# A change to a kernel

A Trainium2 kernel in raw Bass. Each change is traced through the code before it is run; then its result is given, and at the end why.

## The inputs

From the reference program:

~~~python
D_MODEL = 1024
BATCH = 1
SEQ = 256
DEPTH = 1
CHUNK = 64
N_HEADS_A = 4
HEAD_DIM_A = 64
WIDTH_A = N_HEADS_A * 2 * HEAD_DIM_A
Q_BLOCK = 128
N_HEADS_B = 8
HEAD_DIM_B = 64
WIDTH_B = N_HEADS_B * HEAD_DIM_B
N_PREV_CHUNKS = 8
REL_CLIP = 128
IN_COLS = 3 * WIDTH_A + 3 * WIDTH_B + 2 * D_MODEL
N_EXPERTS = 32
TOP_K = 4
D_FF = 1024
SWIGLU_ALPHA = 1.702
SWIGLU_LIMIT = 7.0
EXPERT_BLOCK = 128
DEEPNORM_ALPHA = (2 * DEPTH) ** 0.25
DEEPNORM_BETA = (8 * DEPTH) ** -0.25
LN_EPS = 1e-5
DEPTH_2 = 2
CONV_DIM = D_MODEL // 2
CONV_WIDTH = 3
HG_HEADS = 4
HG_DK = 128
HG_DV = (D_MODEL // 2) // HG_HEADS
HG_FDIM = HG_HEADS * HG_DK
HG_WIDTH = HG_HEADS * HG_DV
SB_HEADS = 16
SB_HEAD_DIM = D_MODEL // SB_HEADS
SB_WIDTH = SB_HEADS * SB_HEAD_DIM
D_FF_2 = 4 * D_MODEL
N_EVEN = (DEPTH_2 + 1) // 2
N_ODD = DEPTH_2 // 2
AB_IN = 3 * CONV_DIM + 2 * HG_FDIM + 2 * HG_WIDTH
AB_MIX = CONV_DIM + HG_WIDTH
EPS = 1e-6
_drawn_inputs = setup_inputs
def setup_inputs(seed=0):
    out = dict(first_inputs(seed))
    for name, value in second_inputs(seed + 1).items():
        if name != "x":
            out[name + "_2"] = value
    return out
def setup_inputs(seed=0):
    import zlib
    import numpy as np
    out = dict(_drawn_inputs(seed))
    spreads = {}
    factors = {'b_gate': 8.0,
     'lambda_q1': 24.707,
     'lambda_k1': 3.845,
     'lambda_q2': 4.682,
     'lambda_k2': 6.963,
     'subln_w': 5.234,
     'rel_bias': 8.0,
     'w_branch_b': 2.9,
     'b_router': 8.0,
     'b_exp_in': 8.0,
     'b_exp_out': 8.0,
     'norm_mix_2': 4.687,
     'norm_mlp_2': 23.16,
     'hg_norm_2': 64.0,
     'lb_logits_2': 7.597,
     'q_norm_2': 200.0,
     'k_norm_2': 200.0,
     'w_qkv_2': 8.0,
     'w_out_c_2': 8.0}
    for name, (base, spread) in spreads.items():
        noise = np.random.default_rng([zlib.crc32(name.encode()), seed]).standard_normal(out[name].shape)
        drawn = base * np.exp(spread * noise) if base else spread * noise
        out[name] = __import__('jax').numpy.asarray(drawn.astype(out[name].dtype))
    for name, factor in factors.items():
        out[name] = (out[name] * factor).astype(out[name].dtype)
    return out
~~~

## The kernel

This version passes the check below. Parts that the changes do not touch are left out, as marked.

~~~python
import math
from contextlib import ExitStack
import concourse.bass as bass
import concourse.mybir as mybir
F32 = mybir.dt.float32
F32R = mybir.dt.float32r
I32 = mybir.dt.int32
ALU = mybir.AluOpType
ACT = mybir.ActivationFunctionType
AX = mybir.AxisListType.X
ds = bass.ds
P = 128
D = 1024
S = 256
TT = S // P
KT = D // P
COLS = 512
CK = 4
RING = 4
# ... lines 20 to 31 left out
E = 32
TOPK = 4
CAP = 64
PASSES = S // CAP
class Core:
    def __init__(self, nc, ctx, dram):
        self.nc, self.ctx, self.dram = nc, ctx, dram
# ... lines 39 to 41 left out
    def sb(self, name, shape, dt=F32, ctx=None):
        return (ctx or self.ctx).enter_context(self.nc.sbuf_tensor(name, shape, dt))
    def sem(self, name):
        return self.ctx.enter_context(self.nc.semaphore(name))
# ... lines 46 to 49 left out
        self.used = c.sem(name + "used")
# ... lines 51 to 60 left out
    c.choice = c.sb("choice", [P, TT, 2, CAP], ctx=c.moe)
    c.slot_number = c.sb("slot_number", [P, SLOTS], ctx=c.moe)
# ... lines 63 to 76 left out
    c.items = Items(c)
def make_split(c, name, ctx):
    c.wh = c.sb("wh" + name, [P, RING, CK, COLS], F32R, ctx=ctx)
    c.wl = c.sb("wl" + name, [P, RING, CK, COLS], F32R, ctx=ctx)
def rows_cols(matrix, row, col):
    return matrix[ds(row, CK * P), ds(col, COLS)].rearrange("(k p) n -> p k n", p=P)
def make(nc, ctx, dram):
    c = Core(nc, ctx, dram)
    c.ident = c.sb("ident", [P, P])
    c.raw = c.sb("raw", [P, RING, CK, COLS])
    with ExitStack() as early:
        c.xth = c.sb("xth", [P, KT, S], F32R, ctx=early)
        c.xtl = c.sb("xtl", [P, KT, S], F32R, ctx=early)
# ... lines 90 to 92 left out
    c.mv = c.sb("mv", [P, TT, 2])
    c.rv = c.sb("rv", [P, TT])
    c.rs = c.sb("rs", [P, TT])
    c.spill = c.sb("spill", [1, PASSES * E + 1], I32)
    c.psum = ctx.enter_context(nc.psum_tensor("banks", [P, 8, COLS], F32))
    c.bank = [c.psum[:, b, :] for b in range(8)]
# ... lines 99 to 101 left out
    c.used = c.sem("used")
    c.rv_ready = c.sem("rv_ready")
    c.rs_ready = c.sem("rs_ready")
    c.turned = c.sem("turned")
    c.xh_ready = c.sem("xh_ready")
    c.xl_ready = c.sem("xl_ready")
# ... lines 108 to 121 left out
def load_chunk(c, sp, n, slot, src, whole=False):
# ... lines 123 to 146 left out
def multiply_rows(c, pe, n, slot, k0, banks, first, last, xh=None, xl=None, long=False, turn=None):
    xh, xl = xh or c.xth, xl or c.xtl
    pe.wait_ge(c.low_ready, n + 1)
    for k in range(CK):
        if turn is not None and k % 2 == 0:
            pe.wait_ge(c.xl_ready, turn + (k0 + k) // 2 + 1)
        for m in range(len(banks)):
            toks = slice(m * P, m * P + P)
            for j, (x, w) in enumerate(((xh, c.wh), (xh, c.wl), (xl, c.wh))):
                mm = pe.matmul(banks[m][:, :], x[:, k0 + k, toks], w[:, slot, k],
                               start=first and k == 0 and j == 0, stop=last and k == CK - 1 and j == 2,
                               skip_group_check=long)
    mm.then_inc(c.used, 1)
def multiply_tile(c, pe, n, slot, k0, bank, m, first, done):
    pe.wait_ge(c.low_ready, n + 1)
    toks = slice(m * P, m * P + P)
    for k in range(CK):
        for j, (x, w) in enumerate(((c.xth, c.wh), (c.xth, c.wl), (c.xtl, c.wh))):
            mm = pe.matmul(bank[:, :], x[:, k0 + k, toks], w[:, slot, k], start=first and k == 0 and j == 0,
                           stop=k == CK - 1 and j == 2, skip_group_check=True)
    mm.then_inc(done, 1)
def multiply_cols(c, pe, n, slot, k0, banks, first, last, xh=None, xl=None, turn=None):
# ... lines 169 to 181 left out
def linked(c, dve, ins):
    c.chain += 1
    ins.then_inc(c.vec_step, 1)
    dve.wait_ge(c.vec_step, c.chain)
# ... lines 186 to 199 left out
        last = dve.scalar_tensor_tensor(x[:, m], x[:, m], c.mv[:, m, 0:1], gain, ALU.subtract, ALU.mult)
# ... lines 201 to 203 left out
        last = dve.scalar_tensor_tensor(x[:, m], x[:, m], c.rs[:, m:m + 1], shift, ALU.mult, ALU.add)
# ... lines 205 to 212 left out
def turn_columns_pe(c, pe, x, at, banks, kt=4):
# ... lines 214 to 219 left out
def turn_act(c, act, v, banks, kt=KT, at=0):
    for b in range(kt // 2):
        act.wait_ge(c.turned, v + b + 1)
        act.activation(c.xth[:, at + 2 * b:at + 2 * b + 2, :], banks[b][:, :].rearrange("p (k s) -> p k s", k=2),
                       ACT.Copy).then_inc(c.xh_ready, 1)
def turn_dve(c, dve, v, banks, kt=KT, at=0):
    for b in range(kt // 2):
        dve.wait_ge(c.xh_ready, v + b + 1)
        part = slice(at + 2 * b, at + 2 * b + 2)
        dve.tensor_tensor(c.xtl[:, part, :], banks[b][:, :].rearrange("p (k s) -> p k s", k=2),
                          c.xth[:, part, :].bitcast(F32), ALU.subtract).then_inc(c.xl_ready, 1)
def turned_all(c, pe, v, kt=KT):
    pe.wait_ge(c.xl_ready, v + kt // 2)
# ... lines 233 to 238 left out
        self.layer, self.first, self.count, self.bank = layer, first, count, bank
        self.chunks = PANEL * count
        self.W = c.chunk
        c.parts += 1
        self.stored = 16 * c.parts
        self.number = c.parts
        self.sums = sums
        self.rows = rows
# ... lines 247 to 254 left out
GROUP = 32
# ... lines 256 to 261 left out
def keep_busy(c, pe, bank, count):
    for _ in range(count):
        pe.matmul(bank[:, 0:P], c.ident[:, :], c.ident[:, :], start=True, stop=True, skip_group_check=True)
# ... lines 265 to 267 left out
        mm = pe.matmul(c.bank[part.bank][k * GROUP:k * GROUP + GROUP, :],
                       c.silu[:, h * CK + k, PANELS - 1 - p:PANELS - 1 - p + GROUP],
                       rows[:, k], start=j == part.given and (k > 0 or part.given == 0),
                       stop=j == part.chunks - 1, skip_group_check=True)
# ... lines 272 to 314 left out
    W = c.chunk
    panels = 10
    after = panels * 2
    w_in = d["w_in"][0]
    c.qka = c.sb("qka", [P, 2, 4, S], ctx=c.mix)
    c.at = c.sb("at", [P, 2, 512], ctx=c.mix)
# ... lines 321 to 340 left out
    normed = c.sem("normed")
# ... lines 342 to 581 left out
def phase_attend(c):
# ... lines 583 to 598 left out
    block = c.block
    with ExitStack() as local:
# ... lines 601 to 603 left out
        at = c.at
# ... lines 605 to 612 left out
        W, after = part.W, part.chunks - GIVEN
# ... lines 614 to 623 left out
        def _(pe):
# ... lines 625 to 644 left out
            def mix(u):
# ... lines 646 to 649 left out
                for j in range(1 if u < diff else 2):
                    for k in range(TT):
# ... lines 652 to 655 left out
                        else:
                            v0 = (2 * h + j) * 64
                            mm = pe.matmul(c.bank[6][:, j * 64:j * 64 + 64], wt, c.vb[:, k, v0:v0 + 64],
# ... lines 659 to 716 left out
        def _(dve):
# ... lines 718 to 763 left out
            for u in range(units + 2):
# ... lines 765 to 768 left out
                if u == units + 1:
                    dve.sem_inc(c.low_ready, after)
# ... lines 771 to 789 left out
    c.pick = c.sb("pick", [P, TT, E], ctx=c.moe)
    c.weight = c.sb("weight", [P, TT, E], ctx=c.moe)
    c.place = c.sb("place", [P, TT, PASSES, E], ctx=c.moe)
    c.place_of = c.place[:, :, :, :].rearrange("p m b e -> p m (b e)")
def phase_merge(c):
    nc, d = c.nc, c.dram
    W = c.chunk
    after = 8
    w_out = d["w_out"][0]
    st, it = c.moe_ring, c.items
    bias_loaded = c.sem("moe_bias_loaded")
    bias_turned = c.sem("moe_bias_turned")
    ln_loaded = c.sem("ln1_loaded")
    merged = c.sem("merged")
    added = c.sem("added")
# ... lines 805 to 814 stand in the diff
    first = c.first_part
    with ExitStack() as local:
# ... lines 817 to 827 stand in the diff
        number = c.sb("number", [P, E], ctx=local)
        lg = c.sb("lg", [P, TT, E], ctx=local)
        top = c.sb("top", [P, TT, 8], ctx=local)
        index = c.sb("index", [P, TT, 8], mybir.dt.uint32, ctx=local)
        indexf = c.sb("indexf", [P, TT, 8], ctx=local)
        gate = c.sb("gate", [P, TT, TOPK], ctx=local)
# ... lines 834 to 839 stand in the diff
            def expert(n):
# ... lines 841 to 854 left out
            for j in range(2):
# ... lines 856 to 862 stand in the diff
            pool.wait_ge(c.folded, 1)
            pool.memset(ones[:, :], 1.0).then_inc(tri_step, 1)
            pool.wait_ge(tri_step, 1)
            pool.affine_select(out=before[:, :], in_=ones[:, :], compare_op=ALU.is_gt, fill=0.0, base=0,
                               pattern=[[1, P]], channel_multiplier=-1).then_inc(tri_step, 1)
# ... lines 868 to 874 stand in the diff
            for n in range(AHEAD, 4):
                split_high(c, act, W + n, (W + n) // RING + 1, n % RING)
            for j, name in enumerate(("ln1_g", "ln1_b")):
                act.dma_start(norm[:, j, :], d[name][0].partition_broadcast(P)).then_inc(ln_loaded, 16)
            act.dma_start(wr[:, :, :], d["w_router"][0].rearrange("(k p) e -> p k e", p=P)).then_inc(ln_loaded, 16)
            act.dma_start(br[:, :], d["b_router"][0].partition_broadcast(P)).then_inc(ln_loaded, 16)
            split_high(c, act, W + 4, (W + 4) // RING + 1, 4 % RING)
# ... lines 882 to 902 stand in the diff
        def _(dve):
# ... lines 904 to 922 left out
            for m in range(TT):
                if m == 0:
                    dve.wait_ge(half_used, 1)
# ... lines 926 to 928 left out
                linked(c, dve, gated(mg[:, m, COLS:D], m, c.bank[6 + m][:, :], slice(COLS, D)))
                dve.tensor_tensor(mg[:, m, COLS:D], mg[:, m, COLS:D], gb[:, m, :], ALU.add).then_inc(merged, 1)
            split_low(c, dve, W + 5, 5 % RING)
# ... lines 932 to 940 stand in the diff
                                                        c.bank[(4, 0)[h] + m][:, :], ALU.mult, ALU.add))
                return dve.bn_stats(c.stats[:, m, h, :], c.x[:, m, cols])
            def stats(m):
# ... lines 944 to 1013 stand in the diff
                                         ALU.is_gt)
# ... lines 1015 to 1021 stand in the diff
            multiply_rows(c, pe, W + 2, 2 % RING, 0, c.bank[0:2], True, True)
            pe.wait_ge(c.mod_kept, 1)
            multiply_tile(c, pe, W + 3, 3 % RING, 0, c.bank[6], 0, True, half_used)
# ... lines 1025 to 1027 left out
            turned_all(c, pe, 8, 4)
            multiply_rows(c, pe, W + 4, 4 % RING, CK, c.bank[4:6], True, False, long=True)
            pe.wait_ge(merged, 4)
# ... lines 1031 to 1076 stand in the diff
FRONT = 2
HALF = 64
FF = 1024
def first_rows(w, k):
# ... lines 1081 to 1086 stand in the diff
            return c.sem("item_" + signal)
        self.chosen = sem("chosen")
        self.gathered = sem("gathered")
        self.low_rows = sem("low_rows")
        self.high_rows = sem("high_rows")
# ... lines 1092 to 1096 left out
        self.turned = sem("turned")
# ... lines 1098 to 1100 left out
        self.y_kept = sem("y_kept")
        self.combined = sem("combined")
# ... lines 1103 to 1114 stand in the diff
                              c.weight[:, m, ds(expert, 1)], ALU.is_equal, ALU.mult)
    x.then_inc(it.weighed, 1)
def gather_pe(c, pe, it, n, par, count):
    pe.wait_ge(it.chosen, n + 1)
    wide = count * CAP
    for g in range(2):
        bank = c.bank[hid_banks(c, par) + g]
        for k in range(CK):
            kk = g * CK + k
            rows = slice(kk // 2 * 2 * P + kk % 2, kk // 2 * 2 * P + kk % 2 + 2 * P - 1, 2)
            for m in range(TT):
                mm = pe.matmul(bank[:, k * wide:k * wide + wide], c.x[:, m, rows],
                               c.choice[:, m, 0:count, :].rearrange("p a s -> p (a s)"),
                               start=m == 0, stop=m == TT - 1)
        mm.then_inc(it.gathered, 1)
def keep_low_act(c, act, it, n, par, count):
    wide = count * CAP
    act.wait_ge(it.gathered, n * 2 + 1)
    act.copy(c.xs[:, 0:CK, 0:wide], c.bank[hid_banks(c, par)][:, 0:CK * wide].rearrange("p (k s) -> p k s", k=CK)
             ).then_inc(it.low_rows, 1)
def keep_high_dve(c, dve, it, n, par, count):
    wide = count * CAP
    dve.wait_ge(it.gathered, n * 2 + 2)
    dve.tensor_copy(c.xs[:, CK:KT, 0:wide],
                    c.bank[hid_banks(c, par) + 1][:, 0:CK * wide].rearrange("p (k s) -> p k s", k=CK)
                    ).then_inc(it.high_rows, 1)
def rows_ready(pe, it, n):
    pe.wait_ge(it.low_rows, n + 1)
    pe.wait_ge(it.high_rows, n + 1)
# ... lines 1144 to 1148 left out
def keep_back_act(c, act, it, seq, par):
    act.wait_ge(it.back_turned, seq + 1)
    act.wait_ge(it.combined, seq + 1)
    act.copy(c.back[:, :], c.bank[hid_banks(c, par) + 1][:, 0:S]).then_inc(it.back_kept, 1)
def first_layer_pe(c, st, pe, k, slot, laps, par, own):
    pe.wait_ge(st.arrived[slot], laps)
    for r in range(2):
        for pn in range(2):
            for half in range(2):
                at = r * 2 * FF + half * FF + pn * COLS
                mm = pe.matmul(c.bank[hid_banks(c, par) + pn][half * HALF:half * HALF + HALF, :],
                               c.xs[:, 2 * k + r, own * CAP:own * CAP + CAP], st.slots[slot][:, at:at + COLS], start=k == 0 and r == 0,
                               stop=k == FIRST - 1 and r == 1, skip_group_check=True)
    mm.then_inc(st.used, 1)
def second_layer_pe(c, st, pe, j, slot, laps, par, halves=None):
    pe.wait_ge(st.arrived[slot], laps)
    for r in range(4):
        if halves is not None and r == 2:
            pe.wait_ge(halves, 16 * (E * ITEM // EXPERT_SLOTS + 1))
        for half in range(2):
            at = r * D + half * COLS
            mm = pe.matmul(c.bank[hid_banks(c, par)][half * HALF:half * HALF + HALF, :], c.acts[:, 4 * j + r, :],
                           st.slots[slot][:, at:at + COLS], start=j == 0 and r == 0, stop=j == SECONDS - 1 and r == 3,
                           skip_group_check=True)
    mm.then_inc(st.used, 1)
def turn_hidden_pe(c, pe, it, seq, par):
    pe.wait_ge(it.gate_kept, seq + 1)
    pe.wait_ge(it.up_kept, seq + 1)
    for q in range(KT):
        pn, at = q // CK, q % CK
        t = pe.transpose(c.bank[hid_banks(c, par) + pn][:, q % CK * P:q % CK * P + P],
                         c.hid[:, pn, at::CK], c.ident[:, :])
    t.then_inc(it.turned, 1)
def combine_pe(c, pe, it, seq, par, tile_done=None):
    pe.wait_ge(it.y_kept, seq + 1)
    pe.wait_ge(it.back_kept, seq + 1)
    for m in range(TT):
        if m and tile_done is not None:
            mm.then_inc(tile_done, 1)
        for half in range(2):
            rows = slice(half * HALF, half * HALF + HALF)
            mm = pe.matmul(c.bank[2 * m + half], c.back[rows, m * P:m * P + P], c.y[rows, :],
# ... lines 1191 to 1203 left out
def keep_y_act(c, st, act, it, seq, par, used):
    act.wait_ge(st.used, used)
    act.wait_ge(it.combined, seq + 1)
    act.copy(c.y[:, :], c.bank[hid_banks(c, par)]).then_inc(it.y_kept, 1)
def swiglu_dve(c, st, dve, it, seq, par, expert, free):
# ... lines 1209 to 1215 left out
    turned = c.psum[:, b0:b0 + 2, :].rearrange("p b (j x) -> p (b j) x", j=CK)
    def bias(at):
        return c.bias_in[:, ds(expert * 16 + at, 8)].unsqueeze(2).to_broadcast([P, 8, CAP])
    dve.wait_ge(it.turned, seq + 2)
# ... lines 1220 to 1233 left out
CYCLE = 10
# ... lines 1235 to 1244 left out
def phase_experts(c):
    nc, d = c.nc, c.dram
    W = c.chunk
    w1, w2 = d["w_exp_in"][0], d["w_exp_out"][0]
    st, it = c.moe_ring, c.items
    moe_loaded = c.sem("moe_loaded")
    weight_turned = c.sem("weight_turned")
    weight_kept = c.sem("weight_kept")
    c.xs = c.sb("xs", [P, KT, 2 * CAP], ctx=c.exp)
# ... lines 1254 to 1268 left out
    def turns(eng, body):
        with eng.Fori(0, E // CYCLE) as i:
            for u in range(CYCLE):
                body(i * CYCLE + u, i, u, True, True)
    ahead, last = E - 2, E - 1
    first_of_last = used(ahead, FIRST - 1)
# ... lines 1275 to 1281 stand in the diff
    c.last_half = st.arrived[(E * ITEM) % EXPERT_SLOTS]
    def load_spill(eng, name):
# ... lines 1284 to 1293 stand in the diff
                        continue
                    sp.wait_ge(st.used, used(seq, j) - EXPERT_SLOTS)
                    e = seq + 1 if layer == 1 else seq
                    w = (w1 if layer == 1 else w2)[ds(e, 1)].rearrange("a r c -> (a r) c")
                    rows = (first_rows if layer == 1 else second_rows)(w, which)
                    if isinstance(seq, int) and seq == last and j == SECONDS - 1:
# ... lines 1300 to 1302 left out
                        sp.dma_start(st.slots[slot(u, j)][:, 2 * D:4 * D], rows[:, 2 * D:4 * D]
                                     ).then_inc(c.last_half, 16)
                    else:
# ... lines 1306 to 1311 stand in the diff
            for u in range(E % CYCLE):
                seq = E // CYCLE * CYCLE + u
# ... lines 1314 to 1327 stand in the diff
                if par and more:
                    keep_low_act(c, act, it, pair(lap, u + 1), 1 - par, 2)
# ... lines 1330 to 1339 left out
            keep_back_act(c, act, it, last, 1)
# ... lines 1341 to 1350 stand in the diff
                if par and more:
                    keep_high_dve(c, dve, it, pair(lap, u + 1), 1 - par, 2)
                swiglu_dve(c, st, dve, it, seq, par, seq, seq * ITEM + (FIRST - ITEM + FRONT + SECONDS))
                if more:
                    dve.wait_ge(it.back_turned, seq + 1)
# ... lines 1356 to 1362 stand in the diff
            dve.wait_ge(it.back_turned, ahead + 1)
# ... lines 1364 to 1366 left out
        @block.tensor
# ... lines 1368 to 1381 stand in the diff
                for h in range(2):
                    pe.matmul(c.bank[2 * m + h], weight_t[:, m * P:m * P + P], bias_out[h],
# ... lines 1384 to 1389 left out
            def turn(seq, lap, u, more, later):
# ... lines 1391 to 1396 left out
                for j, (layer, which) in enumerate(order_of(more)):
# ... lines 1398 to 1401 left out
                    else:
                        if which == 0:
# ... lines 1404 to 1409 stand in the diff
            for k in range(FIRST):
# ... lines 1411 to 1426 left out
def spill_bodies(c):
# ... lines 1428 to 1430 left out
    it = c.items
    def items(eng, name, body):
        count = eng.alloc_register("spill_seq_" + name)
        eng.reg_mov(count, E)
        with eng.If(c.any_spill[name]):
# ... lines 1436 to 1443 left out
            if name == "pe":
                eng.transpose(c.bank[5][:, 0:P], c.ident[:, :], c.ident[:, :]).then_inc(c.moe_summed, 1)
# ... lines 1446 to 1451 left out
            eng.wait_ge(it.combined, E + 1)
# ... lines 1453 to 1459 stand in the diff
        def body(seq, item, e):
# ... lines 1461 to 1466 left out
    def spill_act(act):
# ... lines 1468 to 1473 left out
        items(act, "act", body)
# ... lines 1475 to 1481 stand in the diff
            keep_up_dve(c, st, dve, it, seq, 0, used(seq, FIRST))
            swiglu_dve(c, st, dve, it, seq, 0, e, used(seq, 0))
        items(dve, "dve", body)
    def spill_pe(pe):
        pe.sem_inc(st.used, SPILL_SLOTS)
# ... lines 1487 to 1512 left out
def modulate_act(c, act, v, banks, layer, j, parts=range(KT // 2)):
    shift = mod_cols(c, layer, 3 * j)
    for b in parts:
        act.wait_ge(c.turned, v + b + 1)
# ... lines 1517 to 1519 left out
        h.then_inc(c.xh_ready, 1)
def halve_dve(c, dve, v, parts=range(KT // 2)):
    for b in parts:
        part = slice(2 * b, 2 * b + 2)
        dve.wait_ge(c.xh_ready, v + b + 1)
        linked(c, dve, dve.tensor_copy(c.xth[:, part, :], c.ht[:, part, :]))
        dve.tensor_tensor(c.xtl[:, part, :], c.ht[:, part, :], c.xth[:, part, :].bitcast(F32), ALU.subtract
                          ).then_inc(c.xl_ready, 1)
def turned_half(pe, c, v, h):
    pe.wait_ge(c.xl_ready, v + 2 * h + 2)
FIRST_RMS = 5
def make_second(c):
    c.gate = c.sb("gate_rows", [P, 2, D], ctx=c.two)
    c.diag = c.sb("diag", [P, TT, P], ctx=c.two)
    c.ht = c.sb("ht", [P, KT, S], ctx=c.two)
    c.gain_cols = c.sb("gain_cols", [P, KT], ctx=c.two)
    c.ss = c.sb("ss2", [P, TT], ctx=c.two)
    c.half_ss = c.sb("half_ss", [P, 2, TT], ctx=c.two)
    c.first_ss = c.sb("first_ss", [P, TT], ctx=c.two)
    c.x_ready = c.sem("x_ready")
    c.squared = c.sem("squared")
    c.h_ready = c.sem("h2_ready")
    c.tile_used = c.sem("tile_used")
    c.tiles = 0
# ... lines 1544 to 1555 left out
def root_tile_act(c, act, v, m):
    act.wait_ge(c.rv_ready, v + 1)
    act.activation(c.rs[:, m:m + 1], c.rv[:, m:m + 1], ACT.Sqrt).then_inc(c.rs_ready, 1)
# ... lines 1559 to 1626 left out
    c.kk = [c.sb("kk0", [P, HG, S], ctx=cm), c.sb("kk1", [P, HG, S], ctx=cm)]
# ... lines 1628 to 1686 left out
    W = c.chunk
# ... lines 1688 to 1690 left out
        at = 2 - p % 2 * 2
# ... lines 1692 to 1725 left out
    part.W = c.chunk + 2 * panels
# ... lines 1727 to 1731 left out
    block = c.block
# ... lines 1733 to 1921 left out
    W = c.chunk + PANEL * SCAN_MOD - BEFORE
# ... lines 1923 to 1930 left out
    block = c.block
    with ExitStack() as local:
        qq, kk, key = c.qq, c.kk, c.key
# ... lines 1934 to 2071 left out
        last = dve.tensor_tensor(c.x[:, m, 0:COLS], c.x[:, m, 0:COLS], c.h[:, m, 0:COLS], ALU.add)
# ... lines 2073 to 2120 left out
    W = c.chunk
# ... lines 2122 to 2125 left out
    block = c.block
# ... lines 2127 to 2236 left out
SD = D // SB
def phase_qkv(c):
    nc, d = c.nc, c.dram
    W = c.chunk
# ... lines 2241 to 2245 left out
    normed = c.sem("head_normed")
# ... lines 2247 to 2254 left out
    c.ones = c.sb("ones_sb", [P, S], ctx=cm)
    block = c.block
# ... lines 2257 to 2345 left out
def phase_stick(c):
    nc, d = c.nc, c.dram
    W = c.chunk + PANEL * STICK_MOD
# ... lines 2349 to 2359 left out
    block = c.block
    with ExitStack() as local:
# ... lines 2362 to 2365 left out
        at = c.sb("weights_t", [P, 2, 512], ctx=local)
# ... lines 2367 to 2379 left out
        def _(pe):
# ... lines 2381 to 2398 left out
            def mix(u):
# ... lines 2400 to 2402 left out
                for j in range(2):
                    for k in range(u % 2 + 1):
                        v0 = (u // 2 * 2 + j) * SD
                        mm = pe.matmul(c.bank[6][:, j * SD:j * SD + SD],
# ... lines 2407 to 2533 left out
def program(nc, dram, out):
    with ExitStack() as ctx:
        c = make(nc, ctx, dram)
        c.moe = ExitStack()
# ... lines 2538 to 2556 stand in the diff
                    make_mlp(c)
# ... lines 2558 to 2578 left out
~~~

## The check

Each version is built for the chip and then run in the instruction-level simulator with its race detector on. The run must end, and the outputs must be finite and agree with the reference within bounds. A version can fail by a data race, a semaphore race, a deadlock, NaN or inf, wrong values, a read of memory that it has not written, or a refusal by the build. The simulator fills memory that was never written with NaN and refuses most reads of bytes that still belong to an earlier tile. The race detector takes semaphore waits and drains, with what follows from them, as order. Queue order serves between TensorE's matmuls and transposes, except in the row-tile case below; on another engine it does not order a compute instruction's write after an earlier compute instruction's read, whatever the distance. It also counts as data races, when nothing orders them, two engines on one PSUM bank and 32-partition quadrant, reads included; two matmuls from different row tiles of one tiling mode into one bank and quadrant; and two Pool instructions in which different Q7 cores both read or both write the same 16 partitions, the cores being counted from each operand's start partition. A wait on an engine's compute instruction covers its earlier compute instructions. Most reads of SBUF or PSUM bytes last written under another tensor's name are refused, padding included.

## Change 1, to the kernel above

~~~diff
--- before.py
+++ after.py
@@ -805,10 +805,10 @@
     h_ready = c.sem("h_ready")
     logits_done = c.sem("logits_done")
     logits_kept = c.sem("logits_kept")
-    router_split = c.sem("router_split")
     top_step = c.sem("top_step")
-    picked = c.sem("picked")
+    routed = c.routed = c.sem("routed")
     ranked = c.sem("ranked")
+    c.logits_done = logits_done
     tri_step = c.sem("tri_step")
     block = c.block
     half_used = c.sem("half_used")
@@ -817,11 +817,10 @@
         mg = c.o
         gb = c.at
         norm = c.qka[:, :, :, :].rearrange("p j h s -> p j (h s)")
-        bias_rows = c.o[:, 0, 0:CK * P]
+        c.xs = c.qka[:, 0].rearrange("p h s -> p (h s)").rearrange("p (k s) -> p k s", s=2 * CAP)
+        bias_rows = c.at[:, 0, :]
+        ht = c.o[:, :, :].rearrange("p m (k s) -> p (m k) s", s=S)
         wr = c.sb("wr", [P, KT, E], ctx=local)
-        wrh = c.sb("wrh", [P, KT, E], F32R, ctx=local)
-        wrl = c.sb("wrl", [P, KT, E], F32R, ctx=local)
-        lt = c.sb("logits_t", [E, S], ctx=local)
         br = c.sb("br", [P, E], ctx=local)
         before = c.sb("before", [P, P], ctx=local)
         ones = c.sb("ones", [P, P], ctx=local)
@@ -834,6 +833,7 @@
         gsum = c.sb("gsum", [P, TT], ctx=local)
         hit = c.sb("hit", [P, TT, TOPK, E], ctx=local)
         spillf = c.sb("spillf", [1, PASSES * E + 1], ctx=local)
+        turned_banks = 6, 2
         c.chunk += after
         @block.sync
         def _(sp):
@@ -856,7 +856,6 @@
                 sp.wait_ge(c.used, W + after - RING + 2 * j + 2)
                 expert(3 + 2 * j)
                 expert(4 + 2 * j)
-            sp.wait_ge(logits_done, 1)
             expert(9)
         @block.gpsimd
         def _(pool):
@@ -868,7 +867,7 @@
             pool.wait_ge(tri_step, 2)
             pool.iota(number[:, :], pattern=[[1, E]], base=0, channel_multiplier=0,
                       allow_small_or_imprecise_dtypes=True).then_inc(tri_step, 1)
-            pool.iota(c.slot_number[:, :], pattern=[[0, 2], [1, CAP]], base=0, channel_multiplier=0,
+            pool.iota(c.slot_number[:, :], pattern=[[0, 2], [1, CAP]], base=1, channel_multiplier=0,
                       allow_small_or_imprecise_dtypes=True).then_inc(tri_step, 1)
         @block.scalar
         def _(act):
@@ -882,21 +881,23 @@
             turn_act(c, act, 8, c.bank[2:4], 4, 4)
             for n in range(4 + 1, 4 + AHEAD):
                 split_high(c, act, W + n, (W + n) // RING + 1, n % RING)
-            act.wait_ge(ln_loaded, 64)
-            act.activation(wrh[:, :, :], wr[:, :, :], ACT.Copy).then_inc(router_split, 1)
             turn_act(c, act, 10, c.bank[6:8], 4, 0)
             act.dma_start(bias_rows, d["b_exp_in"][0].rearrange("e (j f) -> (e j) f", f=CK * P)
                           ).then_inc(bias_loaded, 16)
             for n in range(4 + AHEAD, after):
                 split_high(c, act, W + n, (W + n) // RING + 1, n % RING)
-            for m in range(TT):
-                root_tile_act(c, act, 1 + m, m)
+            def keep_turned(m):
+                for g in range(2):
+                    act.wait_ge(c.turned, 12 + 2 * m + g + 1)
+                    act.copy(ht[:, g * CK:g * CK + CK, m * P:m * P + P],
+                             c.bank[turned_banks[m] + g].rearrange("p (k s) -> p k s", k=CK)).then_inc(c.xh_ready, 1)
+            root_tile_act(c, act, 1, 0)
+            keep_turned(0)
+            root_tile_act(c, act, 2, 1)
             act.wait_ge(bias_turned, 1)
             act.copy(c.bias_in[:, :].rearrange("p (x r) -> p x r", r=CK),
-                     c.bank[2].rearrange("p (r x) -> p x r", r=CK))
-            turn_act(c, act, 12, c.bank[4:8])
-            act.wait_ge(logits_done, 1)
-            act.activation(lt[:, :], c.bank[0][0:E, 0:S], ACT.Copy).then_inc(logits_kept, 1)
+                     c.bank[0].rearrange("p (r x) -> p x r", r=CK))
+            keep_turned(1)
             act.wait_ge(top_step, 1)
             act.activation(gate[:, :, :], gate[:, :, :], ACT.Exp).then_inc(top_step, 1)
         @block.vector
@@ -932,9 +933,6 @@
             turn_dve(c, dve, 10, c.bank[6:8], 4, 0)
             for n in range(6, after):
                 split_low(c, dve, W + n, n % RING)
-            dve.wait_ge(router_split, 1)
-            dve.tensor_tensor(wrl[:, :, :], wr[:, :, :], wrh[:, :, :].bitcast(F32), ALU.subtract
-                              ).then_inc(router_split, 1)
             def residual(m, h):
                 cols = slice(h * COLS, h * COLS + COLS)
                 linked(c, dve, dve.scalar_tensor_tensor(c.x[:, m, cols], c.x[:, m, cols], RES,
@@ -944,70 +942,67 @@
                 linked(c, dve, dve.bn_aggr(c.mv[:, m, :], c.stats[:, m].rearrange("p a b -> p (a b)")))
                 linked(c, dve, dve.tensor_scalar(c.rv[:, m:m + 1], c.mv[:, m, 1:2], EPS_LN, None, ALU.add))
                 dve.reciprocal(c.rv[:, m:m + 1], c.rv[:, m:m + 1]).then_inc(c.rv_ready, 1)
-            dve.wait_ge(c.used, W + 7)
-            for m in range(TT):
-                residual(m, 0)
+            def normed(m):
+                linked(c, dve, dve.scalar_tensor_tensor(c.x[:, m], c.x[:, m], c.mv[:, m, 0:1], norm[:, 0, :],
+                                                        ALU.subtract, ALU.mult))
+                dve.wait_ge(c.rs_ready, 2 + m)
+                dve.scalar_tensor_tensor(c.x[:, m], c.x[:, m], c.rs[:, m:m + 1], norm[:, 1, :], ALU.mult, ALU.add
+                                         ).then_inc(h_ready, 1)
+            def route(m):
+                dve.wait_ge(logits_done, m + 1)
+                dve.tensor_tensor(lg[:, m], c.bank[4][:, m * E:m * E + E], br[:, :], ALU.add).then_inc(logits_kept, 1)
+                dve.wait_ge(logits_kept, m + 1)
+                linked(c, dve, dve.max(top[:, m, :], lg[:, m, :]))
+                linked(c, dve, dve.max_index(index[:, m, :], top[:, m, :], lg[:, m, :]))
+                linked(c, dve, dve.tensor_copy(indexf[:, m, :], index[:, m, :]))
+                if m == 0:
+                    dve.wait_ge(tri_step, 4)
+                linked(c, dve, dve.tensor_tensor(hit[:, m], number[:, :].unsqueeze(1).to_broadcast([P, TOPK, E]),
+                                                 indexf[:, m, 0:TOPK].unsqueeze(2).to_broadcast([P, TOPK, E]),
+                                                 ALU.is_equal))
+                dve.tensor_reduce(c.pick[:, m], hit[:, m].rearrange("p k e -> p e k"), AX, ALU.add).then_inc(routed, 1)
             dve.wait_ge(half_used, 2)
+            residual(0, 0)
+            dve.wait_ge(half_used, 3)
             linked(c, dve, residual(0, 1))
             stats(0)
-            linked(c, dve, dve.scalar_tensor_tensor(c.x[:, 0], c.x[:, 0], c.mv[:, 0, 0:1], norm[:, 0, :],
-                                                    ALU.subtract, ALU.mult))
-            dve.wait_ge(c.rs_ready, 2)
-            dve.scalar_tensor_tensor(c.x[:, 0], c.x[:, 0], c.rs[:, 0:1], norm[:, 1, :], ALU.mult, ALU.add
-                                     ).then_inc(h_ready, 1)
+            dve.wait_ge(ln_loaded, 64)
+            normed(0)
+            dve.wait_ge(c.used, W + 7)
+            residual(1, 0)
             dve.wait_ge(c.used, W + 8)
             linked(c, dve, residual(1, 1))
             stats(1)
-            linked(c, dve, dve.scalar_tensor_tensor(c.x[:, 1], c.x[:, 1], c.mv[:, 1, 0:1], norm[:, 0, :],
-                                                    ALU.subtract, ALU.mult))
-            dve.wait_ge(c.rs_ready, 3)
-            dve.scalar_tensor_tensor(c.x[:, 1], c.x[:, 1], c.rs[:, 1:2], norm[:, 1, :], ALU.mult, ALU.add
-                                     ).then_inc(h_ready, 1)
-            turn_dve(c, dve, 12, c.bank[4:8])
-            dve.wait_ge(logits_done, 2)
-            linked(c, dve, dve.tensor_tensor(lg[:, :, :], c.bank[0][:, S:S + TT * E].rearrange("p (m e) -> p m e", m=TT),
-                                             br[:, :].unsqueeze(1).to_broadcast([P, TT, E]), ALU.add))
-            for m in range(TT):
-                last = dve.max(top[:, m, :], lg[:, m, :])
-            linked(c, dve, last)
-            for m in range(TT):
-                last = dve.max_index(index[:, m, :], top[:, m, :], lg[:, m, :])
-            linked(c, dve, last)
-            linked(c, dve, dve.tensor_copy(indexf[:, :, :], index[:, :, :]))
+            normed(1)
+            dve.sem_inc(c.xl_ready, KT // 2)
+            route(0)
+            route(1)
             dve.tensor_tensor(gate[:, :, :], top[:, :, 0:TOPK], top[:, :, 0:1].to_broadcast([P, TT, TOPK]),
                               ALU.subtract).then_inc(top_step, 1)
+            dve.wait_ge(ranked, 1)
+            dve.wait_ge(routed, TT)
+            for m in range(TT):
+                last = dve.scalar_tensor_tensor(c.place[:, m, 0], c.bank[6][:, m * E:m * E + E], 1.0, c.pick[:, m],
+                                                ALU.add, ALU.mult)
+            linked(c, dve, last)
+            choose(c, dve, (0,), it.chosen)
+            choose(c, dve, (1,), it.chosen, 1)
+            for b in range(1, PASSES):
+                last = dve.tensor_scalar(c.place[:, :, b], c.place[:, :, 0], -float(CAP * b), None, ALU.add)
+            linked(c, dve, last)
+            first_high_dve(c, dve, it, 0)
             dve.wait_ge(top_step, 2)
             linked(c, dve, dve.tensor_reduce(gsum[:, :], gate[:, :, :], AX, ALU.add))
             linked(c, dve, dve.reciprocal(gsum[:, :], gsum[:, :]))
             linked(c, dve, dve.tensor_tensor(gate[:, :, :], gate[:, :, :],
                                              gsum[:, :].unsqueeze(2).to_broadcast([P, TT, TOPK]), ALU.mult))
-            dve.wait_ge(tri_step, 3)
-            for m in range(TT):
-                last = dve.tensor_tensor(hit[:, m], number[:, :].unsqueeze(1).to_broadcast([P, TOPK, E]),
-                                         indexf[:, m, 0:TOPK].unsqueeze(2).to_broadcast([P, TOPK, E]), ALU.is_equal)
-            linked(c, dve, last)
-            for m in range(TT):
-                last = dve.tensor_reduce(c.pick[:, m], hit[:, m].rearrange("p k e -> p e k"), AX, ALU.add)
-            last.then_inc(picked, 1)
-            dve.wait_ge(picked, 1)
             for m in range(TT):
                 last = dve.tensor_tensor(hit[:, m], hit[:, m], gate[:, m].unsqueeze(2).to_broadcast([P, TOPK, E]),
                                          ALU.mult)
             linked(c, dve, last)
             for m in range(TT):
                 last = dve.tensor_reduce(c.weight[:, m], hit[:, m].rearrange("p k e -> p e k"), AX, ALU.add)
-            linked(c, dve, last)
-            dve.wait_ge(ranked, 1)
-            for m in range(TT):
-                last = dve.scalar_tensor_tensor(c.place[:, m, 0], c.bank[1][:, m * E:m * E + E], 1.0, c.pick[:, m],
-                                                ALU.add, ALU.mult)
-            linked(c, dve, last)
-            linked(c, dve, dve.tensor_scalar(c.place[:, :, 0], c.place[:, :, 0], -1.0, None, ALU.add))
-            dve.wait_ge(tri_step, 4)
-            choose(c, dve, it, (0, 1))
-            for b in range(1, PASSES):
-                last = dve.tensor_scalar(c.place[:, :, b], c.place[:, :, 0], -float(CAP * b), None, ALU.add)
-            linked(c, dve, last)
+            last.then_inc(routed, 1)
             dve.wait_ge(ranked, 2)
             for b in range(PASSES):
                 last = dve.tensor_scalar(spillf[:, b * E:b * E + E], c.bank[2][0:1, 0:E], float(CAP * b), None,
@@ -1015,7 +1010,8 @@
             linked(c, dve, last)
             linked(c, dve, dve.tensor_reduce(spillf[:, PASSES * E:PASSES * E + 1], spillf[:, E:PASSES * E],
                                              AX, ALU.max))
-            linked(c, dve, dve.tensor_copy(c.spill[:, :], spillf[:, :]))
+            dve.tensor_copy(c.spill[:, :], spillf[:, :]).then_inc(routed, 1)
+            dve.wait_ge(routed, WEIGHTED)
         @block.tensor
         def _(pe):
             turned_all(c, pe, 6, 4)
@@ -1031,46 +1027,46 @@
             turn_columns_pe(c, pe, mg, 4, c.bank[6:8])
             multiply_rows(c, pe, W + 5, 5 % RING, CK, c.bank[0:2], True, False, long=True)
             turned_all(c, pe, 10, 4)
-            multiply_rows(c, pe, W + 6, 6 % RING, 0, c.bank[4:6], False, True, long=True)
-            multiply_tile(c, pe, W + 7, 7 % RING, 0, c.bank[0], 0, False, half_used)
-            multiply_tile(c, pe, W + 7, 7 % RING, 0, c.bank[1], 1, False, c.used)
+            for m in range(TT):
+                for p in range(2):
+                    multiply_tile(c, pe, W + 6 + p, (6 + p) % RING, 0, c.bank[4 - 4 * p + m], m, False,
+                                  c.used if m else half_used)
             def turn_tile(m):
                 pe.wait_ge(h_ready, m + 1)
                 for k in range(KT):
-                    t = pe.transpose(c.bank[4 + k // 2][:, (k % 2) * S + m * P:(k % 2) * S + m * P + P],
+                    t = pe.transpose(c.bank[turned_banks[m] + k // CK][:, k % CK * P:k % CK * P + P],
                                      c.x[:, m, k * P:k * P + P], c.ident[:, :])
-                    if m == TT - 1 and k % 2:
+                    if k % CK == CK - 1:
                         t.then_inc(c.turned, 1)
-            keep_busy(c, pe, c.bank[3], 6)
+            def logits(m):
+                for k in range(KT):
+                    if k % CK == 0:
+                        pe.wait_ge(c.xh_ready, 12 + 2 * m + k // CK + 1)
+                    mm = pe.matmul(c.bank[4][:, m * E:m * E + E], ht[:, k, m * P:m * P + P], wr[:, k, :],
+                                   start=k == 0, stop=k == KT - 1)
+                mm.then_inc(logits_done, 1)
             turn_tile(0)
+            pe.wait_ge(ln_loaded, 64)
+            keep_busy(c, pe, c.bank[3], 5)
+            logits(0)
             pe.wait_ge(bias_loaded, 16)
             for r in range(CK):
-                t = pe.transpose(c.bank[2][:, r * P:r * P + P], bias_rows[:, r::CK], c.ident[:, :])
+                t = pe.transpose(c.bank[0][:, r * P:r * P + P], bias_rows[:, r::CK], c.ident[:, :])
             t.then_inc(bias_turned, 1)
-            keep_busy(c, pe, c.bank[3], 9)
             turn_tile(1)
-            keep_busy(c, pe, c.bank[3], 6)
-            turned_all(c, pe, 12)
-            pe.wait_ge(router_split, 2)
-            for k in range(KT):
-                for j, (w, x) in enumerate(((wrh, c.xth), (wrl, c.xth), (wrh, c.xtl))):
-                    mm = pe.matmul(c.bank[0][0:E, 0:S], w[:, k, :], x[:, k, :],
-                                   start=k == 0 and j == 0, stop=k == KT - 1 and j == 2)
-            mm.then_inc(logits_done, 1)
+            keep_busy(c, pe, c.bank[5], 2)
             pe.wait_ge(logits_kept, 1)
-            for m in range(TT):
-                mm = pe.transpose(c.bank[0][:, S + m * E:S + m * E + E], lt[:, m * P:m * P + P], c.ident[0:E, 0:E])
-            mm.then_inc(logits_done, 1)
-            keep_busy(c, pe, c.bank[6], 12)
-            pe.wait_ge(picked, 1)
+            logits(1)
+            pe.wait_ge(routed, 1)
             pe.wait_ge(tri_step, 3)
-            pe.matmul(c.bank[1][:, 0:E], before[:, :], c.pick[:, 0], start=True, stop=True)
-            pe.matmul(c.bank[1][:, E:2 * E], before[:, :], c.pick[:, 1], start=True, stop=False)
-            pe.matmul(c.bank[1][:, E:2 * E], ones[:, :], c.pick[:, 0], start=False, stop=True).then_inc(ranked, 1)
+            pe.matmul(c.bank[6][:, 0:E], before[:, :], c.pick[:, 0], start=True, stop=True)
+            pe.matmul(c.bank[6][:, E:2 * E], ones[:, :], c.pick[:, 0], start=True, stop=False)
+            keep_busy(c, pe, c.bank[5], 5)
+            pe.wait_ge(routed, TT)
+            pe.matmul(c.bank[6][:, E:2 * E], before[:, :], c.pick[:, 1], start=False, stop=True).then_inc(ranked, 1)
             pe.matmul(c.bank[2][:, 0:E], ones[:, :], c.pick[:, 0], start=True, stop=False)
             pe.matmul(c.bank[2][:, 0:E], ones[:, :], c.pick[:, 1], start=False, stop=True).then_inc(ranked, 1)
-            keep_busy(c, pe, c.bank[6], 4)
-            gather_pe(c, pe, it, 0, 0, 2)
+            first_gather_pe(c, pe, it, 0)
 ITEM = 6
 FIRST = 4
 SECONDS = 2
@@ -1081,6 +1077,8 @@
     return w[ds(k * 2 * P, 2 * P), :].rearrange("(p r) n -> p (r n)", r=2)
 def second_rows(w, j):
     return w[ds(j * 4 * P, 4 * P), :].rearrange("(p r) n -> p (r n)", r=4)
+WEIGHTED = TT + 1
+SPILL_KNOWN = WEIGHTED + 1
 class Items:
     def __init__(self, c):
         def sem(signal):
@@ -1103,12 +1101,33 @@
         self.step = sem("step")
 def hid_banks(c, par):
     return 4 + 2 * par
-def choose(c, dve, it, items):
+def choose(c, dve, items, chosen, at=0):
     for a, item in enumerate(items):
         for m in range(TT):
-            x = dve.tensor_scalar(c.choice[:, m, a, :], c.slot_number[:, 0:CAP], c.place_of[:, m, ds(item, 1)], None,
-                                  ALU.is_equal)
-    x.then_inc(it.chosen, 1)
+            x = dve.tensor_scalar(c.choice[:, m, at + a, :], c.slot_number[:, 0:CAP], c.place_of[:, m, ds(item, 1)],
+                                  None, ALU.is_equal)
+    x.then_inc(chosen, 1)
+def first_gather_pe(c, pe, it, e):
+    pe.wait_ge(it.chosen, e + 1)
+    for g in range(2):
+        bank = c.bank[hid_banks(c, e) + g]
+        for k in range(CK):
+            kk = g * CK + k
+            rows = slice(kk // 2 * 2 * P + kk % 2, kk // 2 * 2 * P + kk % 2 + 2 * P - 1, 2)
+            for m in range(TT):
+                mm = pe.matmul(bank[:, k * CAP:k * CAP + CAP], c.x[:, m, rows], c.choice[:, m, e, :],
+                               start=m == 0, stop=m == TT - 1)
+        mm.then_inc(it.gathered, 1)
+def first_low_act(c, act, it, e):
+    act.wait_ge(it.gathered, 2 * e + 1)
+    act.copy(c.xs[:, 0:CK, e * CAP:e * CAP + CAP],
+             c.bank[hid_banks(c, e)][:, 0:CK * CAP].rearrange("p (k s) -> p k s", k=CK)
+             ).then_inc(it.low_rows, 1)
+def first_high_dve(c, dve, it, e):
+    dve.wait_ge(it.gathered, 2 * e + 2)
+    dve.tensor_copy(c.xs[:, CK:KT, e * CAP:e * CAP + CAP],
+                    c.bank[hid_banks(c, e) + 1][:, 0:CK * CAP].rearrange("p (k s) -> p k s", k=CK)
+                    ).then_inc(it.high_rows, 1)
 def weigh_dve(c, dve, it, item, expert):
     for m in range(TT):
         x = dve.tensor_scalar(c.weighed[:, m, :], c.slot_number[:, :], c.place_of[:, m, ds(item, 1)],
@@ -1275,7 +1294,7 @@
     second_of_ahead = used(ahead, FIRST + SECONDS - 1)
     second_of_last = used(last, SECONDS - 1)
     def pair(lap, u):
-        return lap * (CYCLE // 2) + u // 2
+        return lap * (CYCLE // 2) + (u // 2 + 1)
     block = c.block
     c.any_spill = {}
     c.tile_summed = c.sem("tile_summed")
@@ -1284,10 +1303,9 @@
         c.any_spill[name] = eng.value_load(c.spill[0:1, PASSES * E:PASSES * E + 1], min_val=0, max_val=1)
     with ExitStack() as local:
         bias_out = [t[0:E, :, :].rearrange("p a s -> p (a s)") for t in (c.gate_half, c.up_half)]
-        weight_t = c.sb("weight_t", [E, S], ctx=local)
+        weight_t = c.y[0:E, 0:S]
         @block.sync
         def _(sp):
-            load_spill(sp, "sp")
             def turn(seq, lap, u, more, later):
                 for j, (layer, which) in enumerate(order_of(more, later)):
                     if isinstance(seq, int) and used(seq, j) <= EXPERT_SLOTS:
@@ -1306,6 +1324,8 @@
                         sp.dma_start(st.slots[slot(u, j)], rows).then_inc(st.arrived[slot(u, j)], 16)
             for u in range(CYCLE):
                 turn(u, 0, u, True, True)
+            sp.wait_ge(c.routed, SPILL_KNOWN)
+            load_spill(sp, "sp")
             with sp.Fori(1, E // CYCLE) as i:
                 for u in range(CYCLE):
                     turn(i * CYCLE + u, i, u, True, True)
@@ -1314,14 +1334,17 @@
                 turn(seq, E // CYCLE, u, seq + 1 < E, seq + 2 < E)
         @block.scalar
         def _(act):
-            keep_low_act(c, act, it, 0, 0, 2)
-            load_spill(act, "act")
+            first_low_act(c, act, it, 0)
+            act.wait_ge(c.logits_done, TT)
             for h in range(2):
                 act.dma_start(bias_out[h], d["b_exp_out"][0][:, h * COLS:h * COLS + COLS]).then_inc(moe_loaded, 16)
+            act.wait_ge(c.routed, SPILL_KNOWN)
+            load_spill(act, "act")
             for j, name in enumerate(("ln2_g", "ln2_b")):
                 act.dma_start(c.ln2[:, j, :], d[name][0].partition_broadcast(P)).then_inc(c.ln2_loaded, 16)
             act.wait_ge(weight_turned, 1)
-            act.copy(weight_t[:, :], c.bank[6][0:E, 0:S]).then_inc(weight_kept, 1)
+            act.copy(weight_t, c.bank[3][0:E, 0:S]).then_inc(weight_kept, 1)
+            first_low_act(c, act, it, 1)
             def turn(seq, lap, u, more, later):
                 par = u % 2
                 keep_gate_act(c, st, act, it, seq, par, seq * ITEM + FIRST)
@@ -1341,10 +1364,11 @@
             keep_y_act(c, st, act, it, last, 1, second_of_last)
         @block.vector
         def _(dve):
-            keep_high_dve(c, dve, it, 0, 0, 2)
             dve.tensor_scalar(c.res_ident[:, :], c.ident[:, :], RES, None, ALU.mult)
             weigh_dve(c, dve, it, 0, 0)
+            dve.wait_ge(c.routed, SPILL_KNOWN)
             load_spill(dve, "dve")
+            first_high_dve(c, dve, it, 1)
             def turn(seq, lap, u, more, later):
                 par = u % 2
                 keep_up_dve(c, st, dve, it, seq, par, seq * ITEM + FIRST)
@@ -1356,7 +1380,7 @@
                     weigh_dve(c, dve, it, seq + 1, seq + 1)
                 if not par and later:
                     dve.wait_ge(it.gathered, pair(lap, u) * 2 + 2)
-                    choose(c, dve, it, (seq + 2, seq + 3))
+                    choose(c, dve, (seq + 2, seq + 3), it.chosen)
             turns(dve, turn)
             keep_up_dve(c, st, dve, it, ahead, 0, ahead * ITEM + FIRST)
             swiglu_dve(c, st, dve, it, ahead, 0, ahead, used(ahead - 1, FRONT + SECONDS - 1))
@@ -1368,14 +1392,20 @@
         def _(pe):
             for started in (it.turned, it.combined):
                 pe.sem_inc(started, 1)
-            load_spill(pe, "pe")
-            rows_ready(pe, it, 0)
             for k in range(FIRST):
-                if k == 1:
+                if k == 0:
+                    pe.wait_ge(it.low_rows, 1)
+                if k == 2:
+                    pe.wait_ge(it.high_rows, 1)
+                if k == FIRST - 1:
+                    pe.wait_ge(c.routed, WEIGHTED)
                     for m in range(TT):
-                        t = pe.transpose(c.bank[6][0:E, m * P:m * P + P], c.weight[:, m, :], c.ident[:, :])
+                        t = pe.transpose(c.bank[3][0:E, m * P:m * P + P], c.weight[:, m, :], c.ident[:, :])
                     t.then_inc(weight_turned, 1)
                 first_layer_pe(c, st, pe, k, k, 16, 0, 0)
+            pe.wait_ge(c.routed, SPILL_KNOWN)
+            load_spill(pe, "pe")
+            first_gather_pe(c, pe, it, 1)
             pe.wait_ge(moe_loaded, 32)
             pe.wait_ge(weight_kept, 1)
             for m in range(TT):
@@ -1404,6 +1434,7 @@
                             pe.wait_ge(it.hidden, seq + 1)
                             turn_back_pe(c, pe, it, seq, par)
                         second_layer_pe(c, st, pe, which, slot(u, j), laps(lap, u, j), par)
+            rows_ready(pe, it, 1)
             turns(pe, turn)
             lap = E // CYCLE
             turn_hidden_pe(c, pe, it, ahead, 0)
@@ -1453,7 +1484,7 @@
     def laps(seq, j):
         return seq * (16 * ITEM // SPILL_SLOTS) + 16 * (j // SPILL_SLOTS + 1 - E * ITEM // SPILL_SLOTS)
     def gathers(seq):
-        return seq + (E // 2 - E)
+        return seq + (E // 2 + 1 - E)
     def used(seq, n):
         return seq * ITEM + (SPILL_SLOTS + n - E * ITEM)
     def spill_sp(sp):
@@ -1475,7 +1506,7 @@
     def spill_dve(dve):
         def body(seq, item, e):
             dve.wait_ge(it.gathered, gathers(seq) * 2)
-            choose(c, dve, it, (item,))
+            choose(c, dve, (item,), it.chosen)
             dve.wait_ge(it.back_turned, seq)
             weigh_dve(c, dve, it, item, e)
             keep_high_dve(c, dve, it, gathers(seq), 0, 1)
@@ -2538,19 +2569,20 @@
         make_experts(c)
         with ExitStack() as c.mix:
             phase_in(c)
-            with nc.Block() as c.block:
-                phase_attend(c)
-                phase_merge(c)
+            c.mid = nc.Block()
+            c.block = c.mid.__enter__()
+            phase_attend(c)
+            phase_merge(c)
         c.second = c.chunk
         with ExitStack() as c.two:
             with ExitStack() as c.hgrn:
-                with nc.Block() as c.block:
-                    with ExitStack() as c.exp:
-                        phase_experts(c)
-                    c.moe.close()
-                    make_split(c, "2", c.two)
-                    make_second(c)
-                    phase_project_ab(c)
+                with ExitStack() as c.exp:
+                    phase_experts(c)
+                c.moe.close()
+                make_split(c, "2", c.two)
+                make_second(c)
+                phase_project_ab(c)
+                c.mid.__exit__(None, None, None)
                 with nc.Block() as c.block:
                     phase_recur(c)
                     c.hgrn.close()
~~~

### Trace

1. Hunks in order.
 - Semaphores: `router_split` and `picked` go; `routed` arrives and `logits_done` is kept on `c`.
 - Buffers: `c.xs` becomes a view of `c.qka[:, 0]`, `bias_rows` of `c.at`, `ht` of `c.o`; `wrh`, `wrl` and `lt` go.
 - Sync loses one wait; the `slot_number` iota gets base 1.
 - Scalar: `keep_turned` copies banks 6,7 then 2,3 into `ht`; bias goes through bank 0.
 - Vector: per-tile `normed` and `route` (bank 4), places from bank 6, `choose` twice, `first_high_dve(0)`.
 - TensorE: tile-wise W+6 and W+7, direct fp32 logits, ranks in bank 6, `first_gather_pe(0)`.
 - Constants `WEIGHTED`=3 and `SPILL_KNOWN`=4; helpers `first_gather_pe`, `first_low_act`, `first_high_dve`.
 - Experts: `pair` +1, spill loads later, `weight_t` in `c.y`, weight transposes in bank 3, split waits on `low_rows` and `high_rows`.
 - Spill: `gathers` +1.
 - Program: one block now spans attend through project_ab.

2. Are the tile counts of the last projection right? `half_used` has 1 from W+3. For m=0, p=0 and p=1 raise it to 2 and 3. For m=1 they raise `c.used` to W+7 and W+8. The banks are `4 - 4 * p + m`: 4, 0, 5, 1. `residual(0, 0)` reads bank 4 after `half_used` 2, `residual(0, 1)` bank 0 after 3, `residual(1, 0)` bank 5 after W+7, and `residual(1, 1)` bank 1 after W+8. All match.

3. Does tile turning keep its counts? `t.then_inc(c.turned, 1)` fires at k=3 and k=7, so 12 rises to 14, then 16. `keep_turned(0)` waits 13 and 14; `keep_turned(1)` waits 15 and 16. `xh_ready` ends at 16, and `dve.sem_inc(c.xl_ready, KT // 2)` brings `xl_ready` to 16. The bases for later phases hold.

4. Are the reused banks safe in merge?
 - `logits(0)` writes bank 4 after `xh_ready` 13, which follows `h_ready` 1 and so the bank 4 read.
 - Bias transposes write bank 0 after `h_ready` 1, after `residual(0, 1)`.
 - `keep_busy(c, pe, c.bank[5], 2)` follows `h_ready` 2, after `residual(1, 0)`.
 - `logits(1)` shares bank 4 with the read in `route(0)`, closed by `pe.wait_ge(logits_kept, 1)`.
 - Bank 6 ranks come after `logits(0)` waited for both copies out of banks 6,7; bank 2 totals come after `xh_ready` 16.

5. Does the split rank accumulation hold? In bank 6, columns E:2E start with `ones` and `pick[:, 0]`, then add `before` and `pick[:, 1]`. The busy matmuls between are in bank 5, so their cleared bits are another bank's. The Trainium skill's PSUM page confines a `first_mm` clear to one bank. The sum survives.

6. Does base 1 agree with the places? Place is `(rank + 1) * pick`: a chosen token holds 1..64 in the first pass and an unchosen one 0. Slots are 1..64, so 0 never matches. For pass b, subtracting 64b gives the same range. The dropped `-1.0` is paid by base 1.

7. Are `ht` and `bias_rows` overwritten too soon? `mg` in `c.o` is last read by TensorE before `turned` 12, and `keep_turned` waits 13. `gb` in `c.at` is last read before `merged` 4, which TensorE awaited before the columns that `turn_act(c, act, 10, ...)` copies; the bias DMA comes after that. Closed.

8. Gather counts: items 0 and 1 raise `chosen` to 2 and `gathered` to 4. `pair(0, 0)` is 1, so vector waits `gathered` 4 before choosing 2,3; `pair(0, 2)` is 2. At E=32 the spill's first gather number is 32+17-32=17, one above the old 16. The shift is consistent.

9. First expert, item 0. `first_gather_pe(c, pe, it, 0)` fills `hid_banks(c, 0) + g`, banks 4 and 5. It raises `gathered` to 1 after bank 4 and 2 after bank 5. Scalar reads bank 4 and increments `low_rows`. Vector reads bank 5 in `first_high_dve`: `c.bank[hid_banks(c, e) + 1][:, 0:CK * CAP]`, all partitions, columns 0:256, and then increments `high_rows`.

10. Which wait stands before TensorE reuses those banks? The removed `rows_ready(pe, it, 0)` waited for both semaphores. Now k=0 has `pe.wait_ge(it.low_rows, 1)` only, and `pe.wait_ge(it.high_rows, 1)` comes at k=2. Is bank 5 untouched by k=0 and k=1? `first_layer_pe(c, st, pe, k, k, 16, 0, 0)` has par=0 and writes `c.bank[hid_banks(c, par) + pn]` for pn in 0,1. At k=0, r=0, pn=1, half=0 it writes bank 5, partitions 0..63, columns 0..511; half=1 takes 64..127. So the first trip overwrites the bytes that vector still has to copy.

11. Could another edge order them? `low_rows` comes from scalar, which waits `gathered` 1 before its copy. Scalar's earlier waits (`top_step`, `turned`) precede `first_high_dve`. `st.arrived[0]` is a weight DMA from sync; sync's spill wait on `SPILL_KNOWN` comes only after its first CYCLE turns. TensorE's wait for `routed` 3, to which vector raises it after the high copy, stands at k=3. `sem_inc` on `turned` and `combined` waits for nothing. Nothing places vector's bank 5 read before the k=0 write, and the shared single block has no barrier between the phases. The Trainium skill's PSUM page names a TensorE write against a VectorE read of one bank and quadrant as a collision; the detector counts it even without time overlap.

12. Who writes the high rows under the name read later? In merge `c.xs` is a view of `c.qka`, and `first_high_dve(c, dve, it, 0)` writes there. `phase_experts` still executes `c.xs = c.sb("xs", [P, KT, 2 * CAP], ctx=c.exp)`, which no hunk removes. If bodies are traced where they stand, scalar writes the low rows and TensorE reads all rows in that new tensor. The high rows of item 0 are under the name `qka`, whether or not the addresses coincide. TensorE reads rows 4 and 5 at k=2, so a refused read would follow there, behind the wait on `high_rows`.

13. Weight path: `c.bank[3][0:E, ...]` transposes follow `routed` 3, and bank 3's earlier scalar copy was awaited by `logits(1)`. Item 1 gathers into banks 6,7 after `chosen` 2; the place read from bank 6 came earlier on vector. No further conflict there.

14. Two faults stand. The bank 5 conflict lies in matmuls of k=0, before the `high_rows` wait, and no order exists on any schedule. The name mismatch is met only at k=2. The forecast is a data race on PSUM bank 5 between the first expert's matmul and vector's copy of the gathered high rows.

Verdict before the run: it fails with a data race (chance of passing: 4 in 100).

### Result

The version read memory that it had not written, or went out of bounds.

~~~text
RuntimeError: Attempt to read data for sbuf tensor xs (id: 72) accessed memory that's potentially conflicting with
  - qka (line 43, 
~~~

## Trying a fix

Step 12 found it: the refused read is of `xs` (id 72), in bytes `qka` still holds from merge's `first_high_dve`; the message is cut after line 43. A repair writes item 0's high rows as `xs`, layout unchanged, and closes step 10's bank 5 race.

~~~diff
--- before.py
+++ after.py
@@ -818,5 +818,4 @@
         gb = c.at
         norm = c.qka[:, :, :, :].rearrange("p j h s -> p j (h s)")
-        c.xs = c.qka[:, 0].rearrange("p h s -> p (h s)").rearrange("p (k s) -> p k s", s=2 * CAP)
         bias_rows = c.at[:, 0, :]
         ht = c.o[:, :, :].rearrange("p m (k s) -> p (m k) s", s=S)
@@ -991,5 +990,4 @@
                 last = dve.tensor_scalar(c.place[:, :, b], c.place[:, :, 0], -float(CAP * b), None, ALU.add)
             linked(c, dve, last)
-            first_high_dve(c, dve, it, 0)
             dve.wait_ge(top_step, 2)
             linked(c, dve, dve.tensor_reduce(gsum[:, :], gate[:, :, :], AX, ALU.add))
@@ -1365,4 +1363,5 @@
         @block.vector
         def _(dve):
+            first_high_dve(c, dve, it, 0)
             dve.tensor_scalar(c.res_ident[:, :], c.ident[:, :], RES, None, ALU.mult)
             weigh_dve(c, dve, it, 0, 0)
@@ -1395,7 +1394,5 @@
             for k in range(FIRST):
                 if k == 0:
-                    pe.wait_ge(it.low_rows, 1)
-                if k == 2:
-                    pe.wait_ge(it.high_rows, 1)
+                    rows_ready(pe, it, 0)
                 if k == FIRST - 1:
                     pe.wait_ge(c.routed, WEIGHTED)
~~~

Both halves of item 0 are now written under `xs`, and `k == 0` waits for both copies before banks 4 and 5 are reused. Allocations, counts and later bases stay, and vector's moved copy needs only gathers already issued, so no cycle of waits arises. The remaining risk is left-out code: other expert tensors may lie over merge buffers without the former barrier. That weighs moderately against a pass. Chance of passing: 72 in 100.

The patched version passed the check.

The pass confirms the two mends together: one `xs` is written and read, and both copies precede `k == 0`. Neither hunk was run alone, nor was the patch run on a chip. It cures both, giving up the high copy's place ahead of the weight work. An `xs` allocated once in `c.moe` might keep that place, if space allows. "Gathers already issued" is inexact: vector has awaited only `ranked` 2, which TensorE's gather follows.

## Why change 1 failed

The deciding rule is the check's: most reads of SBUF or PSUM bytes last written under another tensor's name are refused. Before the change both halves of item 0 were copied in the experts phase, after its `xs` was allocated, so one name served throughout. `rows_ready(pe, it, 0)` then ordered both copies before any reuse of their banks.

The second fault comes under another rule of the check: two engines on one PSUM bank and quadrant with no order between them are a data race. No run reported it.

Chip harm from the name fault is unclear. `xs` and `c.qka[:, 0]` both hold 1024 floats per partition (4 KiB), so equal start addresses would give the right data and any other placement wrong rows. The refusal shows overlap, not equality, and the cut message does not say which write of `qka` left the bytes; that it was `first_high_dve` is read from the code. Not run on a chip.

The trace in hindsight. Step 12 found the mechanism. Step 14 ranked it second because the bank 5 matmul comes at k=0 and the read at k=2. It assumed that a race is reported in program position, ahead of a refused read two trips later, and nothing printed supports that.

Step 12's "whether or not the addresses coincide" holds for the name. The message adds that the bytes overlap.

Steps 10 and 11 stand as an argument: `low_rows` does not order vector's bank 5 copy before the k=0 matmul. The patched version puts the `high_rows` wait at k=0 as well, so its pass does not tell whether the check would have reported that conflict. The Trainium skill's PSUM page makes an actual overlap of such accesses a collision on the chip.

To carry over. When a phase writes early through an alias of an old buffer, check whether the next phase still allocates a fresh tensor under the same attribute, and follow each part of it to the name it was written under. Where a refused read and a race both stand, trip order alone does not decide which is reported.
